# A change to a kernel

A Trainium2 kernel in raw Bass. Each change is traced through the code before it is run; then its result is given, and at the end why.

## The inputs

From the reference program:

~~~python
D_MODEL = 1024
BATCH = 1
SEQ = 512
DEPTH = 2
N_HEADS = 16
HEAD_DIM = D_MODEL // N_HEADS
D_FF = -(-8 * D_MODEL // (3 * 256)) * 256
N_A_LAYERS = DEPTH // 2
N_B_LAYERS = DEPTH - N_A_LAYERS
BLOCK = 128
ROPE_THETA = 10000.0
NORM_EPS = 1e-6
DILATED_BRANCHES = ((128, 1), (512, 4), (2048, 16))
N_A_LAYERS_2 = DEPTH // 2
N_B_LAYERS_2 = DEPTH - N_A_LAYERS_2
HG_HEADS = 8
HG_DIM = D_MODEL // HG_HEADS
HG_CHUNK = 32
SW_Q_HEADS = 16
SW_KV_HEADS = 4
SW_HEAD_DIM = D_MODEL // SW_Q_HEADS
SW_GROUP = SW_Q_HEADS // SW_KV_HEADS
SW_WINDOW = 128
REL_BUCKETS = 32
REL_MAX_DIST = 128
FFN_DIM = 2816
CONV_WIDTH = 3
ALPHA = (2.0 * DEPTH) ** 0.25
BETA = (8.0 * DEPTH) ** -0.25
LN_EPS = 1e-5
RMS_EPS = 1e-6
_drawn_inputs = setup_inputs
def setup_inputs(seed=0):
    out = dict(first_inputs(seed))
    for name, value in second_inputs(seed + 1).items():
        if name != "x":
            out[name + "_2"] = value
    return out
def setup_inputs(seed=0):
    import zlib
    import numpy as np
    out = dict(_drawn_inputs(seed))
    spreads = {}
    factors = {'norm_mix': 3.402,
     'norm_kv': 8.0,
     'norm_ffn': 3.038,
     'norm_final': 2.821,
     'hgrn_lb_logits_2': 4.947,
     'hgrn_gnorm_w_2': 29.438,
     'swa_sinks_2': 31.274,
     'rel_bias_2': 4.545,
     'ffn_conv_b_2': 8.0}
    for name, (base, spread) in spreads.items():
        noise = np.random.default_rng([zlib.crc32(name.encode()), seed]).standard_normal(out[name].shape)
        drawn = base * np.exp(spread * noise) if base else spread * noise
        out[name] = __import__('jax').numpy.asarray(drawn.astype(out[name].dtype))
    for name, factor in factors.items():
        out[name] = (out[name] * factor).astype(out[name].dtype)
    return out
~~~

## The kernel

This version passes the check below. Parts that the changes do not touch are left out, as marked.

~~~python
from contextlib import ExitStack
import numpy as np
import concourse.bass as bass
from concourse import mybir
F32 = mybir.dt.float32
F32R = mybir.dt.float32r
I32 = mybir.dt.int32
ALU = mybir.AluOpType
ACT = mybir.ActivationFunctionType
P = 128
S = 512
D = 1024
KT = D // P
SB = S // P
FF = 2816
FT = FF // P
HEADS = 16
HD = D // HEADS
PAIRS = HEADS // 2
HG = 8
WINDOW = 128
BUCKETS = 32
MAX_DIST = 128
SCALE = float(HD) ** -0.5
# ... lines 25 to 28 left out
SLOTS = 3
SLAB = 1024
LINE = 512
TRI = 1280
Q_AT = {3: 0, 2: 512, 0: 896, 1: 1024}
K_AT = {0: 0, 1: 512, 3: 896, 2: 1024}
# ... lines 35 to 37 left out
KV_SLABS = 4
# ... lines 39 to 49 left out
CONST_COLS = _at
LEVELS = 8
class Phase:
    def __init__(self, name, iters, slots):
        self.name, self.iters, self.slots = name, iters, slots
# ... lines 55 to 58 left out
PHASES = [
# ... lines 60 to 70 left out
    _p.first, _p.seen = _n, list(_seen)
# ... lines 72 to 75 left out
PH = {p.name: p for p in PHASES}
_order = [_s for _p in PHASES for _ in range(_p.iters) for _s in _p.slots]
BACK = [min([n - m for m in range(max(n - 4, 0), n) if _order[m] == _order[n]], default=4) for n in range(TOTAL_SLABS)]
SUM_BANK = [6, 7, 0, 1, 2, 3, 4, 5]
ROWS = ["final", "lnmg0", "lnmb0", "lnfg0", "lnfb0", "lnmg1", "lnmb1", "lnfg1", "lnfb1"]
def following(ph, i, k):
    per = len(ph.slots)
    if k >= per:
        if not isinstance(i, int) or i + 1 < ph.iters:
            return following(ph, i + 1, k - per)
        nxt = PHASES.index(ph) + 1
        if nxt == len(PHASES):
            return None
        return following(PHASES[nxt], 0, k - per)
    slot = ph.slots[k]
    each = ph.slots.count(slot)
    return ph.first + i * per + k, slot, ph.seen[slot] + i * each + ph.slots[:k + 1].count(slot)
def back(ph, i, k):
    n, _, _ = following(ph, i, k)
# ... lines 95 to 97 left out
def program(nc, x_t, weights, vectors, conv, consts, levels, sinks, buckets, onehot, rows_d, out_t):
    with ExitStack() as ctx:
        def sb(name, shape, dt=F32):
            return ctx.enter_context(nc.sbuf_tensor(name, shape, dt))
        def sem(name):
            return ctx.enter_context(nc.semaphore(name))
        lead = (nc.sbuf_base + (-nc.sbuf_base) % 32) % LINE
        hT = sb("hT", [P, KT, S])
        xh = sb("xh", [P, KT, S], F32R)
        xl = sb("xl", [P, KT, S], F32R)
        raw = [sb(f"raw{k}", [P, SLAB]) for k in range(SLOTS)]
        wh = [sb(f"wh{k}", [P, SLAB], F32R) for k in range(SLOTS)]
        wl = [sb(f"wl{k}", [P, SLAB], F32R) for k in range(SLOTS)]
# ... lines 111 to 123 left out
        root, inv, power = (norms[:, k * SB:(k + 1) * SB] for k in (14, 15, 16))
# ... lines 125 to 127 left out
            def __init__(self, stage, at=0):
                self.stage, self.at = stage, at
# ... lines 130 to 139 left out
        ps = ctx.enter_context(nc.psum_tensor("ps", [P, 8, S], F32))
        scratch = nc.dram_tensor("bias_rows", (HEADS, 3 * WINDOW), F32, kind="Internal").ap()
# ... lines 142 to 146 left out
        def w3(t, k):
            return t[:, k * P:(k + 1) * P]
# ... lines 149 to 154 left out
        class Signal:
            def __init__(self, name, adds):
                if name not in signals:
                    signals[name] = [sem(name), 0]
                self.sem, self.before = signals[name]
                signals[name][1] += adds
            def __call__(self, n):
                return self.sem, n + self.before
        raw_ready = [sem(f"raw_ready{k}") for k in range(SLOTS)]
        hi_done, lo_done, w_used = sem("hi_done"), sem("lo_done"), sem("w_used")
        vec_in, consts_in, conv_in = sem("vec_in"), sem("consts_in"), sem("conv_in")
# ... lines 166 to 169 left out
        def fetch(sp, ph, i, k, wait=True):
            n, slot, _ = following(ph, i, k)
            if wait:
                sp.wait_ge(lo_done, n - back(ph, i, k) + 1)
            src = weights[n] if isinstance(n, int) else weights[bass.ds(n, 1)].rearrange("a p c -> (a p) c")
            sp.dma_start(raw[slot][:, :], src).then_inc(raw_ready[slot], 16)
        def split_hi(act, ph, i, k, wait=True):
            f = following(ph, i, k)
            if f is None:
                return
            n, slot, seen = f
            act.wait_ge(raw_ready[slot], seen * 16)
            if wait and not (isinstance(n, int) and n < SLOTS):
                act.wait_ge(w_used, n - back(ph, i, k) + 1)
            act.activation(wh[slot][:, :], raw[slot][:, :], ACT.Copy).then_inc(hi_done, 1)
        def split_lo(dve, ph, i, k):
            f = following(ph, i, k)
            if f is None:
                return
            n, slot, _ = f
            dve.wait_ge(hi_done, n + 1)
            dve.tensor_tensor(wl[slot][:, :], raw[slot][:, :], wh[slot][:, :].bitcast(F32),
                              ALU.subtract).then_inc(lo_done, 1)
        def products(pe, out, w_hi, w_lo, m_hi, m_lo, first, last, **kw):
            pe.matmul(out, w_hi, m_hi, start=first, stop=False, **kw)
            pe.matmul(out, w_hi, m_lo, start=False, stop=False, **kw)
            return pe.matmul(out, w_lo, m_hi, start=False, stop=last, **kw)
        def project(pe, ph, i, k, out, mh, ml, x_ready=None, between=None):
            n, slot, _ = following(ph, i, k)
            pe.wait_ge(lo_done, n + 1)
            for t in range(KT):
                if x_ready is not None:
                    pe.wait_ge(x_ready[0], x_ready[1] + t + 1)
                mm = products(pe, out, w3(wh[slot], t), w3(wl[slot], t), mh[:, t, :], ml[:, t, :],
                              t == 0, t == KT - 1)
                if t == KT - 1:
                    mm.then_inc(w_used, 1)
                elif between is not None:
                    between(t)
            if between is not None:
                between(KT - 1)
        def project_two(pe, ph, outs, r, second_free):
            for t in range(KT):
                pe.wait_ge(r.x_ready, r.tiles + t + 1)
                for k in range(2):
                    n, slot, _ = following(ph, 0, k)
                    if t == 0:
                        pe.wait_ge(lo_done, n + 1)
                        if k == 1 and second_free is not None:
                            pe.wait_ge(*second_free)
                    mm = products(pe, outs[k], w3(wh[slot], t), w3(wl[slot], t), xh[:, t, :], xl[:, t, :],
                                  t == 0, t == KT - 1)
# ... lines 222 to 229 stand in the diff
                self.slabs = len(ph.slots) if ph.iters == 2 else len(ph.slots) // 2
                self.rounds = (self.slabs - 3) // 2 if self.slabs > 4 else 0
            def at(self, half, k):
                return (half, k) if self.ph.iters == 2 else (0, half * self.slabs + k)
            def unit(self, pe, half, k, t, jj):
                _, slot, _ = following(self.ph, *self.at(half, k))
                w = slice((t * 4 + jj) * P, (t * 4 + jj + 1) * P)
                return products(pe, ps[:, SUM_BANK[half * 4 + jj], :], wh[slot][:, w], wl[slot][:, w],
                                self.mh[:, 2 * k + t, :], self.ml[:, 2 * k + t, :], k == 0 and t == 0,
                                k == self.slabs - 1 and t == 1)
            def early_unit(self, pe, k, t, jj=0):
# ... lines 241 to 247 stand in the diff
                        n, _, _ = following(self.ph, *self.at(half, k))
                        pe.wait_ge(lo_done, n + 1)
# ... lines 250 to 258 stand in the diff
                            if last and jj < 3:
                                mm.then_inc(self.tile_sum.sem, 1)
                        mm.then_inc(w_used, 1)
            def tile_done(self, n):
                half, jj = divmod(n - 1, 4)
# ... lines 264 to 266 left out
            def pe(self, pe, ready):
# ... lines 268 to 270 left out
                def slab(half, k, i_expr=None):
                    c = k if i_expr is None else 2 * i_expr + k
                    n = ph.first + half * self.slabs + c
                    slot = ph.slots[k]
                    pe.wait_ge(lo_done, n + 1)
                    for jj in range(4):
                        bank = ps[:, SUM_BANK[half * 4 + jj], :]
                        for t in range(2):
# ... lines 279 to 285 left out
                            first = i_expr is None and k == 0 and t == 0
                            last = i_expr is None and k == self.slabs - 1 and t == 1
# ... lines 288 to 311 left out
            def loop_split(self, split, eng, half, c, k):
                n0, slot, seen0 = following(self.ph, half, k + 2)
# ... lines 314 to 321 left out
            def fetches(self, sp):
# ... lines 323 to 327 left out
                for half in range(2):
                    if self.rounds:
                        with sp.Fori(0, self.rounds) as c:
                            for k in range(2):
                                n0, slot, _ = following(ph, half, k)
                                sp.wait_ge(lo_done, 2 * c + (n0 - 1))
                                src = weights[bass.ds(2 * c + n0, 1)].rearrange("a p c -> (a p) c")
# ... lines 335 to 340 left out
            def __init__(self, n, gains, source):
                self.n, self.gain, self.source = n, gains, source
                self.tiles = n * KT
# ... lines 344 to 382 left out
        narrow_ready, spread_done = Signal("narrow_ready", 0), Signal("spread_done", 0)
        def rms_pe_sums(pe, r, bank):
            pe.wait_ge(r.acc_done, r.tiles + KT)
            for b in range(SB):
                mm = pe.matmul(ps[:, bank, b:b + 1], acc[:, b * P:(b + 1) * P], ones[:, 0:1], start=True, stop=True)
            mm.then_inc(r.sum_done, 1)
        def rms_act_narrow(act, r, bank):
            act.wait_ge(r.sum_done, r.n + 1)
            act.activation(root[:, :], ps[:, bank, 0:SB], ACT.Sqrt, scale=1.0 / D,
                           bias=small[:, 0:1]).then_inc(r.root_done, 1)
# ... lines 393 to 395 left out
        def rms_pe_spread(pe, n, bank):
            pe.wait_ge(narrow_ready.sem, n)
            for b in range(SB):
                mm = pe.matmul(ps[:, bank, b * P:(b + 1) * P], inv[:, b:b + 1].broadcast_to([P, P]), const("ident"),
                               start=True, stop=True)
            mm.then_inc(spread_done.sem, 1)
        def rms_dve_spread(dve, r, n, bank):
            dve.wait_ge(spread_done.sem, n)
            dve.tensor_scalar(rstd[:, :], ps[:, bank, :], 1.0, None, ALU.mult).then_inc(r.rstd_ready, 1)
        def add_half(dve, o, half, scale=None, after=None):
# ... lines 406 to 418 left out
            def __init__(self, o, r, sq):
                self.o, self.r, self.sq = o, r, sq
# ... lines 421 to 724 left out
        def tok_rows(pool, o):
            for dst, name in ((grow, o.g), (brow, o.b)):
                if name is not None:
                    src = bass.AP(tensor=rows_d.tensor, offset=ROWS.index(name) * D, ap=[[0, P], [1, D]])
                    pool.dma_start(dst, src).then_inc(o.rows_in.sem, 16)
        def tok_pool(pool, o, slab):
            pool.wait_ge(*o.turned(KT))
            pool.wait_ge(w_used, slab)
# ... lines 733 to 742 left out
        def tok_last_pool(pool, o):
            pool.wait_ge(*o.rows_in(32))
            for b in range(SB - 1):
                h = tokens(b, 1)
                pool.wait_ge(last_normed, b + 1)
                pool.tensor_tensor(h, h, grow[:, S:D], ALU.mult).then_inc(last_scaled, 1)
                pool.wait_ge(last_scaled, b + 1)
                pool.tensor_tensor(h, h, brow[:, S:D], ALU.add).then_inc(last_final, 1)
        class Heads:
            def __init__(self, kind, ph):
# ... lines 753 to 770 stand in the diff
                    self.x2h, self.x2l = a("x2h", [P, KT, S], F32R), a("x2l", [P, KT, S], F32R)
                    self.x2h_done, self.x2_ready = sem("x2h"), sem("x2")
                    self.cosr, self.sinr = const("cos"), const("sin")
                    self.swap = [a(f"swap{n}", [P, S]) for n in range(2)]
                    self.negm, self.den, self.inv = a("negm", [P, 8]), a("den", [P, 8]), a("inv", [P, 8])
                    self.max_done, self.exp_done = sem("dil_max_done"), sem("dil_exp_done")
                    self.inv_done, self.tables = sem("dil_inv_done"), sem("dil_tables")
# ... lines 778 to 785 stand in the diff
        ROWS_AT = [(3, 0, 4 * P), (2, 4 * P, 3 * P), (0, 7 * P, P), (1, 8 * P, 2 * P)]
        last_shift, last_normed = sem("last_shift"), sem("last_normed")
        last_scaled, last_final = sem("last_scaled"), sem("last_final")
        def flat(b0, b1):
            return ps[:, b0:b1, :].rearrange("p b s -> p (b s)")
# ... lines 791 to 794 left out
        def k_bank(j):
            return 6 if j else 7
        def q_bank(j):
            return 7 if j else 6
        def v_bank(j):
            return (6 if j < PAIRS - 1 else 7) if j else 5
        def vT_bank(j):
            return 6 if 0 < j < PAIRS - 1 else 7
        def k_slab(j):
            return 3 * j + (j == 0)
        def q_slab(j):
            return 3 * j + (j > 0)
        def v_slab(j):
            return 3 * j + 2
        def heads_scores(pe, a, j):
            pe.wait_ge(*a.qs_ready(j + 1))
# ... lines 811 to 818 stand in the diff
                q = slice(i * P, (i + 1) * P)
                for hh in range(2):
                    rows = slice(hh * HD, (hh + 1) * HD)
                    mm = pe.matmul(flat(3 * hh, 3 * hh + 3)[:, at:at + n], a.qs[rows, q], a.ks[rows, 0:n],
                                   start=True, stop=True)
                    if i == 1:
                        mm.then_inc(a.z_done.sem, 1)
        def heads_turn(pe, a, j, hh):
            pe.wait_ge(*a.p_ready(2 * j + hh + 1))
            out = flat(3 * hh, 3 * hh + 3)
            for kb in range(SB):
                for i in range(kb, SB):
                    c, at = Q_AT[i] + kb * P, K_AT[kb] + (i - kb) * P
                    mm = pe.transpose(out[:, at:at + P], a.prob[hh][:, c:c + P], const("ident"))
            mm.then_inc(a.pT_done.sem, 1)
        def heads_values(pe, a, j):
            pe.wait_ge(*a.pt_ready(2 * j + 2))
            pe.wait_ge(*a.v_ready(j + 1))
            if j + 1 < PAIRS:
                pe.wait_ge(*a.qs_ready(j + 2))
            else:
                pe.wait_ge(*a.o_ready(j))
# ... lines 841 to 845 left out
            mm.then_inc(a.pv_done.sem, 1)
        def heads_vT(pe, a, j):
            pe.wait_ge(*a.vs_ready(j + 1))
            bank = vT_bank(j)
# ... lines 850 to 852 left out
        def heads_pe(pe, a, o, kvh, kvl):
            for j in range(PAIRS - 1):
# ... lines 855 to 857 left out
                else:
                    pe.wait_ge(*a.v_ready(j + 1))
                project(pe, a.ph, 0, k_slab(j + 1), ps[:, k_bank(j + 1), :], kvh, kvl)
                if j:
                    pe.wait_ge(*a.o_ready(j))
                else:
                    pe.wait_ge(*a.v_ready(1))
# ... lines 865 to 867 left out
                pe.wait_ge(*a.ks_ready(j + 2))
# ... lines 869 to 878 left out
            pe.wait_ge(*a.o_ready(PAIRS - 1))
# ... lines 880 to 884 left out
            pe.wait_ge(*a.pt_ready(2 * j + 1))
            for t in range(2):
                o.early_unit(pe, 0, t, 2)
            heads_turn(pe, a, j, 1)
            for k, t, jj in ((1, 0, 2), (1, 1, 2), (2, 0, 0)):
                o.early_unit(pe, k, t, jj)
# ... lines 891 to 907 stand in the diff
            project(pe, a.ph, 0, k_slab(0), ps[:, k_bank(0), :], a.x2h, a.x2l, x_ready=(a.x2_ready, 0),
                    between=lambda t: rms_pe_spread(pe, 2, 2) if t == 3 else None)
            project(pe, a.ph, 0, v_slab(0), ps[:, v_bank(0), :], a.x2h, a.x2l)
            heads_pe(pe, a, o_dil, a.x2h, a.x2l)
        def heads_hi(act, a, k):
            split_hi(act, a.ph, 0, k)
        def heads_lo(dve, a, k):
            split_lo(dve, a.ph, 0, k)
        def stick_weights_act(act, a, j, hh):
            act.wait_ge(*a.z_done(2 * j + hh + 1))
            src = flat(3 * hh, 3 * hh + 3)[:, 0:TRI]
            act.activation(a.stay[hh][:, :], src, ACT.Sigmoid, scale=-SCALE).then_inc(a.stay_ready, 1)
            act.activation(a.brk[hh][:, :], src, ACT.Sigmoid, scale=SCALE).then_inc(a.brk_ready, 1)
# ... lines 921 to 927 left out
        def swap_act(act, a, n, which, bank):
            act.wait_ge(a.cos_done, n)
            for c in range(4):
                src = ps[(c ^ 1) * 32:(c ^ 1) * 32 + 32, bank, :]
                m = act.activation(a.swap[which][c * 32:(c + 1) * 32, :], src, ACT.Copy)
            m.then_inc(a.swapped, 1)
        def v_act(act, a, j):
            act.wait_ge(*a.vT_done(j + 1))
            act.activation(a.v[:, :, :, :], ps[:, vT_bank(j), :].rearrange("p (b e d) -> p b e d", b=SB, e=2),
                           ACT.Copy).then_inc(a.v_ready.sem, 1)
# ... lines 938 to 968 stand in the diff
            heads_hi(act, a, 3)
            heads_hi(act, a, 4)
            for j in range(PAIRS):
                if j + 1 < PAIRS:
                    v_act(act, a, j)
# ... lines 974 to 990 left out
        def take(dve, a, j, dst, slab, bank):
            dve.wait_ge(w_used, a.ph.first + slab + 1)
            return dve.tensor_tensor(dst[:, :], ps[:, bank, :], rstd[:, :], ALU.mult)
# ... lines 994 to 1014 left out
        def dil_scale_dve(dve, a, j, hh):
# ... lines 1016 to 1018 left out
            dve.reciprocal(a.inv[:, cs], a.den[:, cs]).then_inc(a.inv_done, 1)
# ... lines 1020 to 1024 left out
        def rope_cos_dve(dve, a, dst, slab, bank):
            dve.wait_ge(w_used, a.ph.first + slab + 1)
            dve.tensor_tensor(dst[:, :], ps[:, bank, :], a.cosr[:, :], ALU.mult).then_inc(a.cos_done, 1)
        def rope_sin_dve(dve, a, n, which, dst, ready):
# ... lines 1029 to 1034 left out
            else:
                dve.scalar_tensor_tensor(out=s[:, :], in0=s[:, :], scalar=SCALE, in1=a.sinr[:, :], op0=ALU.mult,
                                         op1=ALU.mult).then_inc(a.sin_done, 1)
                dve.wait_ge(a.sin_done, n)
                dve.scalar_tensor_tensor(out=dst[:, :], in0=dst[:, :], scalar=SCALE, in1=s[:, :], op0=ALU.mult,
# ... lines 1040 to 1076 stand in the diff
            dve.tensor_tensor(a.sinr[:, :], a.sinr[:, :], rstd[:, :], ALU.mult).then_inc(a.tables, 1)
        def dilated_dve(dve, a):
            dve.wait_ge(a.tables, 2)
            rope_cos_dve(dve, a, a.qs, q_slab(0), q_bank(0))
            rope_cos_dve(dve, a, a.ks, k_slab(0), k_bank(0))
            rope_sin_dve(dve, a, 1, 0, a.qs, a.qs_ready)
            rope_sin_dve(dve, a, 2, 1, a.ks, a.ks_ready)
            take(dve, a, 0, a.vs, v_slab(0), v_bank(0)).then_inc(a.vs_ready.sem, 1)
            heads_lo(dve, a, 3)
            for j in range(PAIRS):
# ... lines 1087 to 1093 left out
                else:
                    take(dve, a, j, a.vs, v_slab(j), v_bank(j)).then_inc(a.vs_ready.sem, 1)
# ... lines 1096 to 1109 left out
        class Window:
            def __init__(self, ph):
# ... lines 1112 to 1137 left out
        def win_scores_pe(pe, a, j):
# ... lines 1139 to 1145 left out
            for i, at, k0, n in W_ROWS:
                q = slice(i * P, (i + 1) * P)
                for part in range(3):
                    for hh in range(2):
                        rows = slice(hh * HD, (hh + 1) * HD)
                        qq = (a.ql if part == 2 else a.qh)[b][rows, q]
                        kk = (a.kl if part == 1 else a.kh)[rows, t, k0:k0 + n]
# ... lines 1153 to 1522 left out
        def halves(ap, m, side):
            return ap.rearrange("p (b e m) -> p b e m", e=2, m=m)[:, :, side, :]
# ... lines 1525 to 1532 left out
        def spread(t, m):
            return t.broadcast_to([P, S // (2 * m), m])
# ... lines 1535 to 1701 left out
        def dve_head(dve, g, i, attn, proj):
# ... lines 1703 to 1740 left out
            if attn:
# ... lines 1742 to 1752 left out
                oh = g.oh[:, at, :].rearrange("p a s -> p (a s)")
                ol = g.ol[:, at, :].rearrange("p a s -> p (a s)")
# ... lines 1755 to 1782 left out
        def hgrn_dve(dve, g):
            lb0, lb1 = (vec[:, VEC_AT[n]:VEC_AT[n] + KT] for n in ("lb0", "lb1"))
            dve.tensor_tensor(lbs[:, 1, :], lb0, lb1, ALU.subtract).then_inc(g.lb_diff, 1)
# ... lines 1786 to 1800 left out
        small_ops, stick_zeroed = sem("small_ops"), sem("stick_zeroed")
        stick = Heads("stick", PH["stick"])
        up0 = Up("up0")
        dil = Heads("dilated", PH["dilated"])
        up1 = Up("up1", residual=True)
        residual = up1.residual
        hg = Hgrn(PH["hgrn"])
# ... lines 1808 to 1816 stand in the diff
        o_up2 = Tok(PH["down2"], up2.ah, up2.al, "layer", "lnfg0", "lnfb0", [7, 6, 0, 1, 2, 3, 4, 5])
        o_win = Tok(PH["window_out"], win.oh, win.ol, "layer", "lnmg1", "lnmb1", [6, 7, 0, 1, 2, 3, 4, 5], (1, 2, 3))
        o_up3 = Tok(PH["down3"], up3.ah, up3.al, "last", "lnfg1", "lnfb1", None)
        for o, before in ((o_hg, o_up1), (o_up2, o_hg), (o_win, o_up2), (o_up3, o_win)):
            o.residual_ready = before.affine(SB)
        r_in = Rms(0, "mix0", None)
# ... lines 1823 to 1825 left out
        table, one_hot, rows = stick.table, stick.one_hot, stick.rows
        up_sq = up0.sq
        bias_rows_ready, bias_written, bias_loaded = sem("bias_rows"), sem("bias_written"), sem("bias_loaded")
        sinks_in, sinks_neg = sem("sinks_in"), sem("sinks_neg")
        @block.sync
        def _(sp):
            fetch(sp, PH["stick"], 0, 0, wait=False)
# ... lines 1833 to 1841 stand in the diff
                fetch(sp, PH["stick"], 0, k)
            for o, up in ((o_stick, "up0"), (o_up0, "dilated"), (o_dil, "up1"), (o_up1, "hgrn"),
                          (o_hg, "up2"), (o_up2, "window"), (o_win, "up3"), (o_up3, None)):
                o.fetches(sp)
# ... lines 1846 to 1856 left out
            for b in range(SB):
                for half in range(2):
                    if half == 1 and b < SB - 1:
                        sp.wait_ge(last_final, b + 1)
                    else:
                        sp.wait_ge(*o_up3.final(b + half + 1))
                    sp.dma_start(out_t[b * P:(b + 1) * P, half * S:(half + 1) * S],
                                 tokens(b, half)).then_inc(out_done, 16)
            sp.wait_ge(out_done, 16 * 2 * SB)
        @block.gpsimd
        def _(pool):
# ... lines 1868 to 1871 left out
            pool.memset(stick.diag[:, :], 0.0).then_inc(stick.diag_made, 1)
# ... lines 1873 to 1905 left out
        def _(pe):
            pe.wait_ge(ones_made, 4)
            stick_pe(pe, stick, r_in)
            o_stick.pe(pe, lambda e, last: e.wait_ge(*stick.o_ready(PAIRS)))
            up_pe(pe, up0, r_ffn0, lambda: rms_pe(pe, r_ffn0, 5))
            o_up0.pe(pe, lambda e, last: e.wait_ge(*up0.a_ready(FT if last else FT - 2)))
            dilated_pe(pe, dil, r_mix1)
            o_dil.pe(pe, lambda e, last: e.wait_ge(*dil.o_ready(PAIRS)))
            up_pe(pe, up1, r_ffn1, lambda: rms_pe(pe, r_ffn1, 5))
            tok_pe(pe, o_up1, lambda e, last: e.wait_ge(*up1.a_ready(FT if last else FT - 2)))
            hgrn_pe(pe, hg, o_up1)
            tok_pe(pe, o_hg, lambda e, last: e.wait_ge(hg.o_ready, HG))
            up_pe(pe, up2, o_hg, None)
            tok_pe(pe, o_up2, lambda e, last: e.wait_ge(*up2.a_ready(FT if last else FT - 2)))
            window_pe(pe, win, o_up2)
            tok_pe(pe, o_win, lambda e, last: e.wait_ge(win.o_ready, PAIRS))
            up_pe(pe, up3, o_win, None)
            tok_pe(pe, o_up3, lambda e, last: e.wait_ge(*up3.a_ready(FT if last else FT - 2)))
        @block.scalar
        def _(act):
            act.wait_ge(ones_made, 4)
            act.activation(tiny[:, 0:1], tiny[:, 0:1], ACT.Copy)
            split_hi(act, PH["stick"], 0, 0, wait=False)
# ... lines 1929 to 1944 stand in the diff
            act.wait_ge(bias_written, 16)
            Out_then_rms(o_stick, r_ffn0, up_sq).act(act)
            split_hi(act, up0.start, 0, 2)
            rms_act_root(act, r_ffn0, 5, D, 0)
            up_act(act, up0)
            Out_then_rms(o_up0, r_mix1, up_sq).act(act)
            for j in range(KT):
                if j == 0:
                    act.wait_ge(*o_up0.tile_done(KT))
                act.activation(dil.x2h[:, j, :], hT[:, j, :], ACT.Copy, scale=gain("kv", j)).then_inc(dil.x2h_done, 1)
# ... lines 1955 to 1972 left out
        def _(dve):
            dve.wait_ge(ones_made, 4)
            split_lo(dve, PH["stick"], 0, 0)
            dve.wait_ge(vec_in, 16)
# ... lines 1977 to 1991 stand in the diff
            split_lo(dve, up0.start, 0, 2)
            rms_dve_rstd(dve, r_ffn0)
            dve.wait_ge(r_ffn0.rstd_ready, r_ffn0.n + 1)
            up_dve(dve, up0)
            Out_then_rms(o_up0, r_mix1, up_sq).dve(dve)
            dve.wait_ge(r_mix1.acc_done, r_mix1.tiles + KT)
            for j in range(KT):
                dve.wait_ge(dil.x2h_done, j + 1)
                dve.scalar_tensor_tensor(out=dil.x2l[:, j, :], in0=hT[:, j, :], scalar=gain("kv", j),
                                         in1=dil.x2h[:, j, :].bitcast(F32), op0=ALU.mult,
                                         op1=ALU.subtract).then_inc(dil.x2_ready, 1)
                if j == 3:
                    rms_dve_narrow(dve, r_mix1)
                if j == 5:
                    rms_dve_spread(dve, r_mix1, 2, 2)
                    dve.wait_ge(r_mix1.rstd_ready, r_mix1.n + 1)
# ... lines 2008 to 2013 left out
            dve.wait_ge(r_ffn1.rstd_ready, r_ffn1.n + 1)
# ... lines 2015 to 2025 left out
def constants():
    q = np.arange(P)
    table = np.zeros((P, CONST_COLS), np.float32)
    def put(name, a):
        at, w = CONST_AT[name]
# ... lines 2031 to 2058 left out
def kernel(x, norm_mix, w_qkv_a, w_o_a, norm_kv, w_kv, w_q_b, w_o_b, norm_ffn, w_gate, w_up, w_down, norm_final,
# ... lines 2060 to 2064 left out
    def host(a):
        return np.ascontiguousarray(a)
    def columns(w):
        w = host(w)
        return w.reshape(KT, P, w.shape[1] // P, P).transpose(2, 1, 0, 3).reshape(-1, P, SLAB)
    def halves(w):
        w = host(w)
        return w.reshape(w.shape[0] // (2 * P), 2, P, 2, S).transpose(3, 0, 2, 1, 4).reshape(-1, P, SLAB)
    def interleave(*parts):
        return np.stack(parts, axis=1).reshape(-1, P, SLAB)
    def pairwise(q, k, v):
        slabs = interleave(k, q, v)
        slabs[[0, 1]] = slabs[[1, 0]]
        return slabs
    def wide(w):
        return host(w).reshape(2, 4, P, 4 * HD).transpose(0, 2, 1, 3).reshape(-1, P, SLAB)
    paired = np.concatenate([np.arange(h * HD, (h + 1) * HD) for pair in PAIR_HEADS for h in pair])
    qkv, kv = host(w_qkv_a)[0], host(w_kv)
    hin = host(hgrn_w_in_2)[0]
# ... lines 2084 to 2090 stand in the diff
        interleave(columns(hin[:, D:2 * D]), columns(hin[:, :D]), columns(hin[:, 2 * D:3 * D]), columns(hin[:, 3 * D:])),
        halves(host(hgrn_w_out_2)[0]),
        interleave(columns(fin[0][:, :FF]), columns(fin[0][:, FF:])), halves(host(ffn_w_out_2)[0]),
        columns(skv[:, :4 * HD]), wide(skv[:, 4 * HD:]), columns(host(swa_w_q_2)[0][:, paired]),
# ... lines 2095 to 2128 left out
~~~

## The check

Each version is built for the chip and then run in the instruction-level simulator with its race detector on. The run must end, and the outputs must be finite and agree with the reference within bounds. A version can fail by a data race, a semaphore race, a deadlock, NaN or inf, wrong values, a read of memory that it has not written, or a refusal by the build. The simulator fills memory that was never written with NaN and refuses most reads of bytes that still belong to an earlier tile. The race detector takes semaphore waits and drains, with what follows from them, as order. Queue order serves between TensorE's matmuls and transposes, except in the row-tile case below; on another engine it does not order a compute instruction's write after an earlier compute instruction's read, whatever the distance. It also counts as data races, when nothing orders them, two engines on one PSUM bank and 32-partition quadrant, reads included; two matmuls from different row tiles of one tiling mode into one bank and quadrant; and two Pool instructions in which different Q7 cores both read or both write the same 16 partitions, the cores being counted from each operand's start partition. A wait on an engine's compute instruction covers its earlier compute instructions. Most reads of SBUF or PSUM bytes last written under another tensor's name are refused, padding included.

## Change 1, to the kernel above

~~~diff
--- before.py
+++ after.py
@@ -222,8 +222,8 @@
                     if t == KT - 1:
                         mm.then_inc(w_used, 1)
         class Out:
-            def __init__(self, ph, mh, ml, early=False):
-                self.ph, self.mh, self.ml, self.early = ph, mh, ml, early
+            def __init__(self, ph, mh, ml, early=False, late=None):
+                self.ph, self.mh, self.ml, self.early, self.late = ph, mh, ml, early, late
                 self.ahead = 3 if early else 2
                 self.tile_sum = Signal("tile_sum", KT - 2)
                 self.h_ready = Signal("h_ready", KT)
@@ -241,7 +241,9 @@
                 if t == 0:
                     n, _, _ = following(self.ph, *self.at(0, k))
                     pe.wait_ge(lo_done, n + 1)
-                self.unit(pe, 0, k, t, jj)
+                mm = self.unit(pe, 0, k, t, jj)
+                if self.late[k] == [] and (t, jj) == (1, 3):
+                    mm.then_inc(w_used, 1)
             def short_pe(self, pe, ready):
                 for half in range(2):
                     for k in range(self.slabs):
@@ -250,9 +252,11 @@
                         last = k == self.slabs - 1
                         tiles = [0, 1, 2, 3]
                         if half == 0 and not last:
-                            tiles = [3, 1]
+                            tiles = self.late[k]
+                            if not tiles:
+                                continue
                         for jj in tiles:
-                            if half == 0 and k == 0 and jj == 1:
+                            if half == 0 and (jj == 1 and k == 0 or last and jj == 0):
                                 ready(pe, True)
                             for t in range(2):
                                 mm = self.unit(pe, half, k, t, jj)
@@ -753,18 +757,22 @@
                 self.kind, self.ph = kind, ph
                 a = Arena(kind)
                 self.oh, self.ol = a("oh", [P, KT, S], F32R), a("ol", [P, KT, S], F32R)
-                self.qs, self.ks, self.vs = a("qs", [P, S]), a("ks", [P, S]), a("vs", [P, S])
-                self.v = a("v", [P, SB, 2, HD])
+                self.qs, self.ks = a("qs", [P, S]), a("ks", [P, S])
+                if kind == "stick":
+                    self.v = a("v", [P, SB, D])
+                else:
+                    self.vs = a("vs", [P, S])
+                    self.v = a("v", [P, SB, 2, HD])
                 self.prob = [a(f"p{hh}", [P, TRI]) for hh in range(2)]
                 self.pt = [a(f"pt{hh}", [P, TRI]) for hh in range(2)]
                 if kind == "stick":
                     self.stay = [a(f"stay{hh}", [P, TRI]) for hh in range(2)]
                     self.brk = [a(f"brk{hh}", [P, TRI]) for hh in range(2)]
                     self.left, self.diag = [a(f"left{hh}", [P, TRI]) for hh in range(2)], a("diag", [P, S])
-                    self.sq = a("sq", [P, 2, S])
+                    self.sq = self.pt[0][:, 0:2 * S].rearrange("p (b s) -> p b s", b=2)
                     self.one_hot = cst[:, CONST_COLS:CONST_COLS + 3 * WINDOW]
                     self.table = cst[:, CONST_COLS + 3 * WINDOW:CONST_COLS + 3 * WINDOW + HEADS]
-                    self.rows = a("rows", [P, 3 * WINDOW])
+                    self.rows = self.pt[1][:, 0:3 * WINDOW]
                     self.stay_ready, self.brk_ready = sem("stick_stay_ready"), sem("stick_brk_ready")
                     self.scan_done, self.diag_made = sem("stick_scan_done"), sem("stick_diag_made")
                 else:
@@ -778,8 +786,12 @@
                     self.cos_done, self.swapped = sem("dil_cos_done"), sem("dil_swapped")
                     self.sin_done = sem("dil_sin_done")
                 self.qs_ready, self.ks_ready = Signal("pair_qs_ready", PAIRS), Signal("pair_ks_ready", PAIRS)
-                self.vs_ready, self.vT_done = Signal("pair_vs_ready", PAIRS), Signal("pair_vT_done", PAIRS)
-                self.v_ready, self.z_done = Signal("pair_v_ready", PAIRS), Signal("pair_z_done", HEADS)
+                if kind == "stick":
+                    self.v_ready = sem("stick_v_ready")
+                else:
+                    self.vs_ready, self.vT_done = Signal("pair_vs_ready", PAIRS), Signal("pair_vT_done", PAIRS)
+                    self.v_ready = Signal("pair_v_ready", PAIRS)
+                self.z_done = Signal("pair_z_done", HEADS)
                 self.p_ready, self.pT_done = Signal("pair_p_ready", HEADS), Signal("pair_pT_done", HEADS)
                 self.pt_ready, self.pv_done = Signal("pair_pt_ready", HEADS), Signal("pair_pv_done", PAIRS)
                 self.oh_ready, self.o_ready = Signal("pair_oh_ready", PAIRS), Signal("pair_o_ready", PAIRS)
@@ -811,8 +823,6 @@
             pe.wait_ge(*a.ks_ready(j + 1))
             if j:
                 pe.wait_ge(*a.pt_ready(2 * j))
-            elif a.kind == "stick":
-                pe.wait_ge(bias_rows_ready, 1)
             for i, at, n in ROWS_AT:
                 if j == 0 and i == 1:
                     pe.wait_ge(*a.vs_ready(1))
@@ -891,17 +901,114 @@
             heads_values(pe, a, j)
             for k, t, jj in ((2, 1, 0), (2, 0, 2), (2, 1, 2)):
                 o.early_unit(pe, k, t, jj)
+        V_SLABS = 8
+        def sk_slab(j):
+            return V_SLABS + 2 * j
+        def sq_slab(j):
+            return V_SLABS + 2 * j + 1
+        def stick_v_pe(pe, a, r, group, after):
+            for kk in range(4):
+                n, slot, _ = following(a.ph, 0, 4 * group + kk)
+                pe.wait_ge(lo_done, n + 1)
+                for t in range(2):
+                    if group == 0:
+                        pe.wait_ge(r.x_ready, r.tiles + 2 * kk + t + 1)
+                    w = slice(t * S, (t + 1) * S)
+                    for b in range(SB):
+                        at = slice(b * P, (b + 1) * P)
+                        mm = products(pe, ps[:, 4 * group + b, :], xh[:, 2 * kk + t, at], xl[:, 2 * kk + t, at],
+                                      wh[slot][:, w], wl[slot][:, w], kk == 0 and t == 0, kk == 3 and t == 1)
+                    if t == 1:
+                        mm.then_inc(w_used, 1)
+                    if (kk, t) in after:
+                        after[kk, t]()
+        def stick_project(pe, a, slab, bank, tiles):
+            n, slot, _ = following(a.ph, 0, slab)
+            if tiles[0] == 0:
+                pe.wait_ge(lo_done, n + 1)
+            for t in tiles:
+                mm = products(pe, ps[:, bank, :], w3(wh[slot], t), w3(wl[slot], t), xh[:, t, :], xl[:, t, :],
+                              t == 0, t == KT - 1)
+            if tiles[-1] == KT - 1:
+                mm.then_inc(w_used, 1)
+        def stick_scores(pe, a, j):
+            pe.wait_ge(*a.qs_ready(j + 1))
+            pe.wait_ge(*a.ks_ready(j + 1))
+            if j:
+                pe.wait_ge(*a.pt_ready(2 * j))
+            else:
+                pe.wait_ge(a.v_ready, 2 * SB)
+            for i, at, n in ROWS_AT:
+                q = slice(i * P, (i + 1) * P)
+                for hh in range(2):
+                    rows = slice(hh * HD, (hh + 1) * HD)
+                    mm = pe.matmul(flat(3 * hh, 3 * hh + 3)[:, at:at + n], a.qs[rows, q], a.ks[rows, 0:n],
+                                   start=True, stop=True)
+                    if i == 1:
+                        mm.then_inc(a.z_done.sem, 1)
+        def stick_values(pe, a, j):
+            pe.wait_ge(*a.pt_ready(2 * j + 2))
+            if j:
+                pe.wait_ge(*a.o_ready(j))
+            for kb in range(SB):
+                for side in range(2):
+                    c0, c1 = max(kb * P, side * 2 * P), (side + 1) * 2 * P
+                    if c0 >= c1:
+                        continue
+                    at = K_AT[kb] + c0 - kb * P
+                    for hh in range(2):
+                        mm = pe.matmul(ps[hh * HD:(hh + 1) * HD, 2 + 3 * side, 2 * P + c0 % (2 * P):S],
+                                       a.v[:, kb, j * P + hh * HD:j * P + (hh + 1) * HD],
+                                       a.pt[hh][:, at:at + c1 - c0], start=kb == 0, stop=kb == 2 * side + 1,
+                                       skip_group_check=True)
+            mm.then_inc(a.pv_done.sem, 1)
         def stick_pe(pe, a, r):
-            project_two(pe, a.ph, [ps[:, 6, :], ps[:, 7, :]], r, None)
-            pe.wait_ge(sinks_in, 32)
-            pe.wait_ge(sinks_neg, 1)
-            pe.matmul(ps[0:HEADS, 4, 0:3 * WINDOW], table[0:BUCKETS + 1, :], one_hot[0:BUCKETS + 1, :],
-                      start=True, stop=True).then_inc(small_ops, 1)
-            rms_pe_sums(pe, r, 3)
-            pe.wait_ge(consts_in, 16)
-            project(pe, a.ph, 0, v_slab(0), ps[:, v_bank(0), :], xh, xl,
-                    between=lambda t: rms_pe_spread(pe, 1, 2) if t == 2 else None)
-            heads_pe(pe, a, o_stick, xh, xl)
+            def bias_rows():
+                pe.wait_ge(sinks_in, 32)
+                pe.wait_ge(sinks_neg, 1)
+                pe.matmul(ps[0:HEADS, 4, 0:3 * WINDOW], table[0:BUCKETS + 1, :], one_hot[0:BUCKETS + 1, :],
+                          start=True, stop=True).then_inc(small_ops, 1)
+            def spread():
+                pe.wait_ge(consts_in, 16)
+                rms_pe_spread(pe, 1, 6)
+            stick_v_pe(pe, a, r, 0, {(1, 1): bias_rows, (2, 1): lambda: rms_pe_sums(pe, r, 7), (3, 0): spread})
+            pe.wait_ge(bias_rows_ready, 1)
+            pe.wait_ge(r.rstd_ready, r.n + 1)
+            stick_v_pe(pe, a, r, 1, {})
+            pe.wait_ge(a.v_ready, SB)
+            stick_project(pe, a, sk_slab(0), 0, range(KT))
+            stick_project(pe, a, sq_slab(0), 1, range(KT))
+            pe.wait_ge(a.v_ready, 2 * SB)
+            stick_project(pe, a, sk_slab(1), 6, range(0, 2))
+            for j in range(PAIRS - 1):
+                stick_scores(pe, a, j)
+                stick_project(pe, a, sk_slab(j + 1), 6, range(2, KT))
+                stick_project(pe, a, sq_slab(j + 1), 7, range(KT))
+                heads_turn(pe, a, j, 0)
+                heads_turn(pe, a, j, 1)
+                pe.wait_ge(*a.ks_ready(j + 2))
+                if j + 2 < PAIRS:
+                    stick_project(pe, a, sk_slab(j + 2), 6, range(0, 2))
+                else:
+                    o_stick.early_unit(pe, 0, 0)
+                    o_stick.early_unit(pe, 0, 1)
+                stick_values(pe, a, j)
+            j = PAIRS - 1
+            stick_scores(pe, a, j)
+            for k, t, jj in ((1, 0, 0), (1, 1, 0), (2, 0, 0), (2, 1, 0), (0, 0, 1), (0, 1, 1), (1, 0, 1), (1, 1, 1)):
+                o_stick.early_unit(pe, k, t, jj)
+            heads_turn(pe, a, j, 0)
+            for k, t, jj in ((2, 0, 1), (2, 1, 1)):
+                o_stick.early_unit(pe, k, t, jj)
+            pe.wait_ge(*a.pt_ready(2 * j + 1))
+            for k, t, jj in ((0, 0, 2), (0, 1, 2)):
+                o_stick.early_unit(pe, k, t, jj)
+            heads_turn(pe, a, j, 1)
+            for k, t, jj in ((0, 0, 3), (0, 1, 3)):
+                o_stick.early_unit(pe, k, t, jj)
+            stick_values(pe, a, j)
+            for k, t, jj in ((1, 0, 2), (1, 1, 2), (2, 0, 2), (2, 1, 2)):
+                o_stick.early_unit(pe, k, t, jj)
         def dilated_pe(pe, a, r):
             project(pe, a.ph, 0, q_slab(0), ps[:, q_bank(0), :], xh, xl, x_ready=(r.x_ready, r.tiles))
             rms_pe_sums(pe, r, 3)
@@ -938,31 +1045,35 @@
         def pt_act(act, a, j, hh):
             act.wait_ge(*a.pT_done(2 * j + hh + 1))
             act.activation(a.pt[hh][:, :], flat(3 * hh, 3 * hh + 3)[:, 0:TRI], ACT.Copy).then_inc(a.pt_ready.sem, 1)
+        def stick_v_act(act, a, group):
+            act.wait_ge(w_used, a.ph.first + 4 * group + 4)
+            for b in range(SB):
+                act.activation(a.v[:, b, group * S:(group + 1) * S], ps[:, 4 * group + b, :], ACT.Copy,
+                               scale=inv[:, b:b + 1]).then_inc(a.v_ready, 1)
         def stick_act(act, a):
-            heads_hi(act, a, 3)
-            heads_hi(act, a, 4)
+            heads_hi(act, a, 5)
+            heads_hi(act, a, 6)
+            act.wait_ge(narrow_ready.sem, 1)
+            stick_v_act(act, a, 0)
+            for n in range(7, 11):
+                heads_hi(act, a, n)
+            stick_v_act(act, a, 1)
+            heads_hi(act, a, 11)
+            heads_hi(act, a, 12)
             act.wait_ge(consts_in, 16)
             act.wait_ge(a.diag_made, 1)
             act.activation(a.diag[:, S - P:S], const("ident"), ACT.Copy).then_inc(a.diag_made, 1)
             act.wait_ge(stick_zeroed, 1)
+            act.wait_ge(bias_written, 16)
             for j in range(PAIRS):
-                if j + 1 < PAIRS:
-                    v_act(act, a, j)
                 stick_weights_act(act, a, j, 0)
                 stick_weights_act(act, a, j, 1)
-                heads_hi(act, a, 3 * j + 5)
-                if j == PAIRS - 2:
-                    heads_hi(act, a, 3 * j + 6)
-                if j + 1 < PAIRS:
-                    if j < PAIRS - 2:
-                        heads_hi(act, a, 3 * j + 6)
-                    pt_act(act, a, j, 0)
-                    pt_act(act, a, j, 1)
-                    heads_hi(act, a, 3 * j + 7)
-                else:
-                    pt_act(act, a, j, 0)
-                    v_act(act, a, j)
-                    pt_act(act, a, j, 1)
+                if j < PAIRS - 1:
+                    heads_hi(act, a, 13 + 2 * j)
+                pt_act(act, a, j, 0)
+                pt_act(act, a, j, 1)
+                if j < PAIRS - 1:
+                    heads_hi(act, a, 14 + 2 * j)
         def dilated_act(act, a):
             swap_act(act, a, 1, 0, q_bank(0))
             swap_act(act, a, 2, 1, k_bank(0))
@@ -1040,37 +1151,34 @@
                                          op1=ALU.add).then_inc(ready.sem, 1)
         def heads_out_dve(dve, a, j):
             dve.wait_ge(*a.pv_done(j + 1))
-            src = ps[:, 7, :]
-            dve.tensor_scalar(a.oh[:, j, :], src, 1.0, None, ALU.mult).then_inc(a.oh_ready.sem, 1)
+            oh, ol = a.oh[:, j, :], a.ol[:, j, :]
+            if a.kind == "stick":
+                src = ps[:, 2:6:3, 2 * P:S]
+                oh, ol = (x.rearrange("p (b s) -> p b s", b=2) for x in (oh, ol))
+            else:
+                src = ps[:, 7, :]
+            dve.tensor_scalar(oh, src, 1.0, None, ALU.mult).then_inc(a.oh_ready.sem, 1)
             dve.wait_ge(*a.oh_ready(j + 1))
-            dve.tensor_tensor(a.ol[:, j, :], src, a.oh[:, j, :].bitcast(F32), ALU.subtract).then_inc(a.o_ready.sem, 1)
+            dve.tensor_tensor(ol, src, oh.bitcast(F32), ALU.subtract).then_inc(a.o_ready.sem, 1)
         def stick_dve(dve, a):
-            take(dve, a, 0, a.qs, q_slab(0), q_bank(0)).then_inc(a.qs_ready.sem, 1)
-            take(dve, a, 0, a.ks, k_slab(0), k_bank(0)).then_inc(a.ks_ready.sem, 1)
-            take(dve, a, 0, a.vs, v_slab(0), v_bank(0)).then_inc(a.vs_ready.sem, 1)
-            heads_lo(dve, a, 3)
-            heads_lo(dve, a, 4)
+            for n in range(6, 11):
+                heads_lo(dve, a, n)
+            take(dve, a, 0, a.ks, sk_slab(0), 0).then_inc(a.ks_ready.sem, 1)
+            heads_lo(dve, a, 11)
+            take(dve, a, 0, a.qs, sq_slab(0), 1).then_inc(a.qs_ready.sem, 1)
             dve.wait_ge(a.diag_made, 2)
             dve.wait_ge(stick_zeroed, 1)
             for j in range(PAIRS):
                 if j:
                     heads_out_dve(dve, a, j - 1)
+                heads_lo(dve, a, 12 + 2 * j)
                 stick_weights_dve(dve, a, j, 0)
                 if j + 1 < PAIRS:
-                    take(dve, a, j + 1, a.ks, k_slab(j + 1), k_bank(j + 1)).then_inc(a.ks_ready.sem, 1)
-                else:
-                    take(dve, a, j, a.vs, v_slab(j), v_bank(j)).then_inc(a.vs_ready.sem, 1)
+                    take(dve, a, j + 1, a.ks, sk_slab(j + 1), 6).then_inc(a.ks_ready.sem, 1)
                 stick_weights_dve(dve, a, j, 1)
-                heads_lo(dve, a, 3 * j + 5)
-                if j == PAIRS - 2:
-                    heads_lo(dve, a, 3 * j + 6)
                 if j + 1 < PAIRS:
-                    take(dve, a, j + 1, a.qs, q_slab(j + 1), q_bank(j + 1)).then_inc(a.qs_ready.sem, 1)
-                    if j < PAIRS - 2:
-                        heads_lo(dve, a, 3 * j + 6)
-                    if j + 2 < PAIRS:
-                        take(dve, a, j + 1, a.vs, v_slab(j + 1), v_bank(j + 1)).then_inc(a.vs_ready.sem, 1)
-                    heads_lo(dve, a, 3 * j + 7)
+                    heads_lo(dve, a, 13 + 2 * j)
+                    take(dve, a, j + 1, a.qs, sq_slab(j + 1), 7).then_inc(a.qs_ready.sem, 1)
             heads_out_dve(dve, a, PAIRS - 1)
         def rope_tables(dve, a):
             dve.tensor_tensor(a.cosr[:, :], a.cosr[:, :], rstd[:, :], ALU.mult).then_inc(a.tables, 1)
@@ -1808,9 +1916,9 @@
         up2 = Up("up2", 0)
         win = Window(PH["window"])
         up3 = Up("up3", 1)
-        o_stick = Out(PH["stick_out"], stick.oh, stick.ol, True)
+        o_stick = Out(PH["stick_out"], stick.oh, stick.ol, True, [[], [3], [3]])
         o_up0 = Out(PH["down0"], up0.ah, up0.al)
-        o_dil = Out(PH["dilated_out"], dil.oh, dil.ol, True)
+        o_dil = Out(PH["dilated_out"], dil.oh, dil.ol, True, [[3, 1], [3, 1], [3, 1]])
         o_up1 = Tok(PH["down1"], up1.ah, up1.al, "rms", "final", None, [6, 7, 0, 1, 2, 3, 4, 5])
         o_hg = Tok(PH["hgrn_out"], hg.oh, hg.ol, "layer", "lnmg0", "lnmb0", [6, 7, 2, 3, 0, 1, 4, 5], (2, 3, 0, 1),
                    [6, 7, 2, 3, 0, 1, 4, 5])
@@ -1833,9 +1941,10 @@
             sp.dma_start(vec[:, :], vectors).then_inc(vec_in, 16)
             for j in range(KT):
                 sp.dma_start(hT[:, j, :], x_t[j * P:(j + 1) * P, :]).then_inc(x_in[j], 16)
-                if j == 0:
+                if j == 2:
                     fetch(sp, PH["stick"], 0, 1, wait=False)
-            fetch(sp, PH["stick"], 0, 2, wait=False)
+                if j == 5:
+                    fetch(sp, PH["stick"], 0, 2, wait=False)
             sp.dma_start(cst[:, 0:CONST_COLS], consts).then_inc(consts_in, 16)
             sp.dma_start(cvt[:, :, :, :], conv).then_inc(conv_in, 16)
             for k in range(3, 3 * PAIRS):
@@ -1929,16 +2038,16 @@
             act.wait_ge(vec_in, 16)
             for j in range(KT):
                 rms_act_x(act, r_in, [j])
-                if j == 0:
-                    split_hi(act, PH["stick"], 0, 1, wait=False)
-                else:
+                if j:
                     rms_act_sq(act, r_in, stick.sq, [j - 1])
-                if j == 5:
-                    split_hi(act, PH["stick"], 0, 2, wait=False)
+                if j in (2, 5):
+                    split_hi(act, PH["stick"], 0, 1 + j // 4, wait=False)
             rms_act_sq(act, r_in, stick.sq, [KT - 1])
+            split_hi(act, PH["stick"], 0, 3)
             act.wait_ge(small_ops, 1)
             act.activation(rows[0:HEADS, :], ps[0:HEADS, 4, 0:3 * WINDOW], ACT.Copy).then_inc(bias_rows_ready, 1)
-            rms_act_narrow(act, r_in, 3)
+            split_hi(act, PH["stick"], 0, 4)
+            rms_act_narrow(act, r_in, 7)
             act.wait_ge(bias_rows_ready, 1)
             act.dma_start(scratch, rows[0:HEADS, :]).then_inc(bias_written, 16)
             stick_act(act, stick)
@@ -1977,15 +2086,16 @@
             for j in range(KT):
                 h_wait(dve, None, j)
                 rms_dve_x(dve, r_in, j)
-                if j == 0:
-                    split_lo(dve, PH["stick"], 0, 1)
-                else:
+                if j:
                     rms_dve_acc(dve, r_in, stick.sq, [j - 1])
-                if j == 5:
-                    split_lo(dve, PH["stick"], 0, 2)
+                if j in (2, 5):
+                    split_lo(dve, PH["stick"], 0, 1 + j // 4)
             rms_dve_acc(dve, r_in, stick.sq, [KT - 1])
+            split_lo(dve, PH["stick"], 0, 3)
+            split_lo(dve, PH["stick"], 0, 4)
             rms_dve_narrow(dve, r_in)
-            rms_dve_spread(dve, r_in, 1, 2)
+            split_lo(dve, PH["stick"], 0, 5)
+            rms_dve_spread(dve, r_in, 1, 6)
             dve.wait_ge(r_in.rstd_ready, r_in.n + 1)
             stick_dve(dve, stick)
             Out_then_rms(o_stick, r_ffn0, up_sq).dve(dve)
@@ -2084,7 +2194,7 @@
     skv = host(shared_w_kv_2)
     fin = host(ffn_w_in_2)
     stream = [
-        pairwise(columns(qkv[:, :D]), columns(qkv[:, D:2 * D]), columns(qkv[:, 2 * D:])), halves(host(w_o_a)[0]),
+        halves(qkv[:, 2 * D:]), interleave(columns(qkv[:, D:2 * D]), columns(qkv[:, :D])), halves(host(w_o_a)[0]),
         interleave(columns(host(w_gate)[0]), columns(host(w_up)[0])), halves(host(w_down)[0]),
         pairwise(columns(host(w_q_b)[0]), columns(kv[:, :D]), columns(kv[:, D:])), halves(host(w_o_b)[0]),
         interleave(columns(host(w_gate)[1]), columns(host(w_up)[1])), halves(host(w_down)[1]),
~~~

### Trace

**1. The hunks.**
- `Out` gains `late`; `early_unit` increments `w_used` for a fully early slab; `short_pe` takes its tiles from `late` and adds a `ready` wait.
- Stick arena: `v` becomes [P, 4, 1024] and `vs` goes; `sq` aliases `pt[0]`, `rows` aliases `pt[1]`; `v_ready` is a plain semaphore.
- `heads_scores` loses the `bias_rows_ready` wait.
- New PE code: V into banks 0-7, K and Q into 0, 1, then 6, 7; values into banks 2 and 5, columns 256:512.
- `stick_act`, `heads_out_dve`, `stick_dve`: new slab numbers and banks.
- `late` tables, fetch order, prologue splits 1-5, rms banks 7 and 6.
- Host stream: 8 V slabs, then K and Q interleaved; still 24 slabs.

**2. Space.** The stick arena gains 16384 − 2048 bytes for `v` and loses 2048 (`vs`), 4096 (`sq`) and 1536 (`rows`): +6656 bytes per partition. The `Arena` lines are left out, so no total can be formed.

**3. Slab chain.** `n - back + 1` is taken as n − 2, for three rotating slots; `PHASES` is left out. ACT splits 0-4 in the prologue, 5-12 in `stick_act`, then 13+2j and 14+2j for j ≤ 6, ending at 26. DVE splits 0-5, 6-11, then 12+2j and 13+2j, ending at 26 at j=7. Each slab is split once, in ascending order. PE increments `w_used` for slabs 0-23 in order; slab 24 increments at unit (0,1,3), and `short_pe` skips it through `continue`.

**4. Can the prologue deadlock?** Hi 3 needs `w_used` ≥ 1, which needs x tiles 0-1 and lo 0. `bias_rows` runs after slab 1 (count 2); ACT copies the rows, then hi 4 (≥ 2). The sums follow slab 2 (count 3); ACT takes the root, DVE lo 3, lo 4, narrow. PE slab 3 at t=0 needs lo 3, then `spread` needs narrow. DVE lo 5 needs hi 5 (≥ 3, met), then `rms_dve_spread`. PE finishes slab 3 and waits `rstd_ready`, which arrives. Hi 6 needs ≥ 4. No cycle forms.

**5. Group 1 and the first projections.** Banks 4, 6 and 7 are reused by group 1. Bank 4 is closed by `pe.wait_ge(bias_rows_ready, 1)`, bank 6 by `rstd_ready`, bank 7 by root → narrow → spread. `stick_v_act` group 0 reads banks 0-3 after `w_used` ≥ 4, group 1 reads 4-7 after ≥ 8. PE writes banks 0 and 1 after `v_ready` ≥ 4, bank 6 after ≥ 8. Hi 10 (≥ 8) precedes the group 1 copy, and lo 10 precedes the K take; hi 11 needs 9, hi 12 needs 10, both reached before scores 0. `inv[:, b]` is per token, matching the token partitions of V, and ACT waits `narrow_ready`.

**6. Loop deadlock.** At trip j, PE needs lo(11+2j) for Q(j+1), done by DVE in trip j−1. DVE lo(12+2j) needs hi(12+2j), the last ACT line of trip j−1, needing `w_used` ≥ 10+2j: Q(j) done in PE trip j−1. Hi(13+2j) needs 11+2j, K(j+1), issued right after the scores and before the turns. At j=6 the early units need lo 24, the first split of DVE trip 6. At j=7 units need lo 25 and lo 26; hi 26 needs count 24, given by Q7. All close.

**7. Do the values collide with banks 2 and 5?** `flat(0,3)[:, 0:1280]` covers bank 2 columns 0:256, so the bytes are disjoint, but the Trainium skill, PSUM — Partial Sum Buffer, states that two engines in one bank and quadrant collide even at different addresses.
- PE values j follow `pt_ready(2j+2)`, which covers ACT's earlier reads and, through `p_ready`, the weights.
- DVE `heads_out_dve(j)` reads after `pv_done`. Meanwhile PE runs scores j+1. `ROWS_AT` spans columns 0:512, 512:896, 896:1024 and 1024:1280. The i=1 row is `at = 8*P = 1024`, n=256: bank 2 for hh=0, bank 5 for hh=1, all 128 partitions.

**8. What orders scores j+1 after `heads_out_dve(j)`?** `stick_scores(pe, a, j+1)` waits `qs_ready(j+2)`, `ks_ready(j+2)` and `pt_ready(2j+2)`.
- On DVE, trip j ends with the Q(j+1) take, which increments `qs_ready` to j+2. `heads_out_dve(dve, a, j)` is the first line of trip j+1, after that take; the K take is earlier still.
- `pt_ready(2j+2)` comes from ACT copies that precede values j.
- `o_ready(j+1)` is first waited on in `stick_values(j+1)`, later than the scores.

At j=0: values 0 increments `pv_done` to 1. DVE reads `ps[:, 2:6:3, 256:512]` twice, in `tensor_scalar` and `tensor_tensor`. PE, with `qs_ready(2)`, `ks_ready(2)` and `pt_ready(2)` satisfied, issues scores 1, whose i=1 matmuls write banks 2 and 5 on all quadrants. Neither side waits on the other. ACT's sigmoids over columns 0:1280, gated only by `z_done`, read the same banks with no order against those DVE reads either. This is a bank conflict, repeated for j=0..6, whatever the timing.

**9. Would the written-bits break first?** In values, kb=0 has `start=True` for each side and head. The heads write partitions 0:64 and 64:128, different quadrants, and the sides different banks. Later kb add onto set bits: kb=1 side 0 writes columns 384:512 from `pt` at 512; kb=3 side 1 writes 384:512 from 896. Scores j+1 clear bits only after the group ends. Both heads contract over 128 partitions, so no second row tile arises. The arithmetic stands.

**10. Remaining places.**
- Aliases: `sq` is last read by the DVE accumulation, ordered before `pt[0]` is written through `acc_done` → PE → `pT_done`. `rows` is closed by `act.wait_ge(bias_written, 16)`. Both keep the tensor's name.
- Bank 7: Q(j+2) is written after scores j+1 waited `qs_ready(j+2)`. Bank 6: written after `ks_ready(j+2)`.
- Early units: jj=0 uses bank 6, jj=1 bank 7, jj=2 bank 0 after `pt_ready(15)`, jj=3 bank 1 likewise. They read `oh` tiles 0-5 after `o_ready(5)` (values 5, tiles 0-1) and `o_ready(6)` (values 6, tiles up to 5). Slab 3 reads tiles 6-7 behind the new `last and jj == 0` wait.
- `o_dil` keeps `[3, 1]` and gains one harmless wait.

**11. Weighing.** No deadlock or wrong value shows in the printed lines, and the space total cannot be formed. The fault of step 8 is independent of schedule: DVE's read of banks 2 and 5 for pair 0 is unordered with the PE write of scores 1 and with ACT's following reads. The forecast is a data race reported as a PSUM bank conflict.

Verdict before the run: it fails with a data race (chance of passing: 7 in 100).

### Result

The version failed with a data race.

~~~text
PsumBankConflict: PSUM bank conflict (core 0): DVE READ(ps) and the earlier PE WRITE(ps) both use PSUM bank 2, partitions 0-31, and nothing orders them: the earlier instruction is PE instruction #350 and engine DVE is only synchronized with PE instructions through #343.
Prior Instruction I-1527 :  PE Matmult out=[dt.float32@ps_set+1024:[[4096, 128], [1, 256]]] in=[dt.float32@stick_ks_53_set:[[512, 64], [1, 256]], dt.float32@stick_qs_52_set+128:[[512, 64], [1, 128]]] start_tensor_calc=True stop_tensor_calc=True tile_size=(64, 128) tile_position=(0, 0)  update:S[pair_z_done]++1
Current Instruction I-11420 : DVE TensorScalarPtr wait:S[pair_pv_done]>=1 out=[dt.float32r@stick_oh_50_set:[[4096, 128], [1, 512]]] in=[dt.float32@ps_set+1280:[[4096, 128], [1536, 2], [1, 256]], 1] op0=AluOpType.mult reverse0=False op1=AluOpType.bypass reverse1=False apply_transpose=False is_tensor_scalar_addr=False is_scalar_tensor_tensor=False is_tensor_tensor_scan=False negate_second_output=False  update:S[pair_oh_ready]++1
~~~

## Trying a fix

Step 8. PE #350 is row `i == 1` of `stick_scores(pe, a, 1)`, head 0 (`ps_set+1024`); DVE I-11420 is the `tensor_scalar` of `heads_out_dve(dve, a, 0)`. Only that row writes banks 2 and 5, so it must wait for `o_ready(j)`.

~~~diff
--- before.py
+++ after.py
@@ -940,4 +940,6 @@
                 pe.wait_ge(a.v_ready, 2 * SB)
             for i, at, n in ROWS_AT:
+                if j and i == 1:
+                    pe.wait_ge(*a.o_ready(j))
                 q = slice(i * P, (i + 1) * P)
                 for hh in range(2):
~~~

`o_ready(j)` follows both DVE reads of pair j-1; the sigmoids follow through `z_done`. No cycle forms: `heads_out_dve(j-1)` opens DVE trip j and needs only `pv_done(j)`, from values issued before these scores. Space and counts stay unchanged. Pair 7 is covered by `ready(pe, True)` before the second half of `short_pe`. The remaining risk is a hidden later fault, chiefly an arena overlap in left-out lines. Chance of passing: 83 in 100.

The patched version passed the check.

The run confirms that the wait orders DVE's reads before the `i == 1` score row; the patched version was not run on a chip. It cures the fault and keeps the change. "Only that row writes banks 2 and 5" holds among score rows: `heads_turn` and `stick_values` write them too, later in the trip. The in-order PE gives up overlapping later projections with those reads. The `o_ready(j)` wait in `stick_values` becomes redundant.

## Why change 1 failed

The rule comes from the check and from the Trainium skill, PSUM — Partial Sum Buffer: two engines may not use one bank and 32-partition quadrant unordered, even on disjoint columns. Before the change `heads_out_dve` read `ps[:, 7, :]`, outside score banks 0-5.

By the skill, on a chip such accesses overlapping in time raise `PSUM_COLLISION` and can corrupt the read (not run).

The trace in hindsight. Steps 7 and 8 decided it, and both hold. Step 2 left the space total open; the version was built and simulated, so the +6656 bytes fit. Steps 3 to 6 took `back` as 3 with `PHASES` left out; the patched version ran to the end, which agrees with their finding of no deadlock. The ACT-against-DVE overlap of step 8 was not reported in the failing run. The added wait orders it too, because the sigmoids wait on `z_done`, which the `i == 1` matmuls increment.

To carry over. When a matmul output moves into spare columns of a PSUM bank already in use, list every access to that bank and quadrant, not just to those columns. Check that semaphore waits or drains, or what follows from them, order the evacuating read against the TensorE writes and against any other engine's reads and writes there.
